# A change to a kernel

A Trainium2 kernel in raw Bass. Each change is traced through the code before it is run; then its result is given, and at the end why.

## The inputs

From the reference program:

~~~python
D_MODEL = 1024
BATCH = 1
SEQ = 256
DEPTH = 2
DEC_BATCH = 8
DEC_SEQ = 8
PAST_LEN = 256
PAGE_SIZE = 128
N_EVEN = (DEPTH + 1) // 2
N_ODD = DEPTH // 2
H_A = 4
DK_A = 128
DV_A = 128
CONV_A = 4
CHUNK_A = 64
QKV_A = H_A * (2 * DK_A + DV_A)
D_B = 512
CONV_B = 3
IN_EVEN = QKV_A + H_A * DV_A + 2 * H_A + 3 * D_B
CAT_EVEN = H_A * DV_A + D_B
H_C = 16
HD_C = 64
BRANCHES = ((128, 1), (512, 4), (2048, 16))
WINDOW_MAX = 2048
BAND_BLK = 128
N_GROUPS = 4
E_PER_GROUP = 8
TOP_K_IN_GROUP = 2
D_EXPERT = 256
EPS = 1e-6
kernel_name = 'hybrid_deltanet_shortconv_dilatedattn_hmoe_step'
~~~

The reference program's inputs, by name, type and shape:

~~~text
x_prompt: float32 [1, 256, 1024]
x_sample: float32 [8, 8, 1024]
state_a_ssm: float32 [1, 8, 4, 128, 128]
state_a_conv: float32 [1, 8, 3, 1536]
state_b_conv: float32 [1, 8, 2, 512]
cache_c_k: float32 [1, 8, 256, 16, 64]
cache_c_v: float32 [1, 8, 256, 16, 64]
c_prompt: float32 [1, 1024]
c_sample: float32 [8, 1024]
w_ada: float32 [2, 1024, 6144]
b_ada: float32 [2, 6144]
norm1: float32 [2, 1024]
norm2: float32 [2, 1024]
norm_f: float32 [1024]
w_in_even: float32 [1, 1024, 3592]
conv_a_w: float32 [1, 4, 1536]
a_log: float32 [1, 4]
dt_bias: float32 [1, 4]
o_gain_a: float32 [1, 128]
conv_b_w: float32 [1, 3, 512]
w_out_even: float32 [1, 1024, 1024]
w_qkv_odd: float32 [1, 1024, 3072]
w_out_odd: float32 [1, 1024, 1024]
w_router_group: float32 [2, 1024, 4]
b_router_group: float32 [2, 4]
w_router_expert: float32 [2, 1024, 32]
b_router_expert: float32 [2, 32]
w_exp_gate: float32 [2, 4, 8, 1024, 256]
w_exp_up: float32 [2, 4, 8, 1024, 256]
w_exp_down: float32 [2, 4, 8, 256, 1024]
~~~

## The kernel

This version passes the check below. Parts that the changes do not touch are left out, as marked.

~~~python
from contextlib import ExitStack
import numpy as np
import concourse.bass as bass
from concourse import mybir
F32 = mybir.dt.float32
F32R = mybir.dt.float32r
I32 = mybir.dt.int32
ALU = mybir.AluOpType
ACT = mybir.ActivationFunctionType
AX = mybir.AxisListType
P = 128
D = 1024
C = D // P
NP_, NS, NB = 256, 64, 8
LS = NS // NB
T = NP_ + NS
TT = [(0, 128), (128, 128), (256, 64)]
NCOND = 1 + NB
# ... lines 19 to 28 left out
SLOTS = 64
# ... lines 30 to 34 left out
PAIRS, QUADS = NG * NE // 2, NG * NE // 4
QS = 4 * SLOTS
# ... lines 37 to 47 left out
    same = (j // LS == i // LS)[:, :NS]
# ... lines 49 to 75 left out
def trunk_program(nc, I, O):
    at, n = {}, 0
    for k, v in constants().items():
        at[k] = (n, n + v.shape[1])
# ... lines 80 to 86 left out
    with ExitStack() as ctx:
        def sb(name, shape, dt=F32):
            return ctx.enter_context(nc.sbuf_tensor(name, shape, dt))
        def sem(name):
            return ctx.enter_context(nc.semaphore(name))
# ... lines 92 to 94 left out
        with nc.sbuf_tensor("hT", [P, C, T], F32) as hT, nc.sbuf_tensor("scratch", [P, C, T], F32) as scratch:
            pass
        with nc.sbuf_tensor("farA", [P, 2, 2, D], F32) as farA:
# ... lines 98 to 101 left out
        mod = sb("mod", [P, 2, 6, C, NCOND])
# ... lines 103 to 111 left out
        combine = [nc.dram_tensor(f"combine{l}", (2 * T, D), F32) for l in range(2)]
        tiny = sb("tiny", [P, 512])
        ARENA = 28080
        with nc.sbuf_tensor("arena", [P, ARENA], F32) as arena:
            pass
        BEFORE_PARTS = 11648
        with ExitStack() as split_parts:
            def part(name, shape, dt=F32R):
# ... lines 120 to 125 left out
        permT = sb("permT", [P, 2, T], F32R)
        with nc.sbuf_tensor("farB", [P, 2, D], F32) as farB:
            pass
        ysB = sb("ysB", [P, 2, D], F32R)
        HG_AT = 5 * D + 6 * QS + 2 * T + 2 * D
        MID_ROW_AT = HG_AT + 2 * C * QS
        sb("above_moe", [P, ARENA - HG_AT])
        def K(name, rows=P):
            a, b = at[name]
            return const[0:rows, a:b]
# ... lines 136 to 228 left out
        EXTRA_AT = [19008, 23104, 14912]
# ... lines 230 to 237 left out
        def ysplit(k):
            return ysA[:, k % 3, :, :] if k % 3 < 2 else ysB[:, :, :]
        def far_rows(k):
            return farA[:, k % 3, 0, :] if k % 3 < 2 else farB[:, 0, :]
        banks = ctx.enter_context(nc.psum_tensor("bank", [P, NBANK * 512], F32))
        bank = [banks[:, 512 * i:512 * i + 512] for i in range(NBANK)]
# ... lines 244 to 537 left out
                tiles(("row", *MID_PAIRS[0]), 1)
# ... lines 539 to 544 left out
                tiles(("row", *MID_PAIRS[1]), 1)
# ... lines 546 to 557 left out
        bank_full = [sem(f"bank_full{i}") for i in range(NBANK)]
# ... lines 559 to 581 left out
        slot_of, load_no, before = {}, {}, {}
# ... lines 583 to 604 left out
        unit_loaded = [sem(f"unit_loaded{i}") for i in range(R + 6)]
# ... lines 606 to 637 left out
        ld_const, ld_rowsM, ld_rows = sem("ld_const"), sem("ld_rowsM"), sem("ld_rows")
        ld_x, ld_small, ld_router1 = sem("ld_x"), sem("ld_small"), sem("ld_router1")
        ld_states, ld_amask = sem("ld_states"), sem("ld_amask")
        sent = sem("sent")
        ktok_sent = sem("ktok_sent")
        NROWSM, NROWS, NSMALL = 6, 4, 8
        half_used = sem("half_used")
        vstep, astep, pstep = sem("vstep"), sem("astep"), sem("pstep")
        y_sent = sem("y_sent")
        dve_results, act_results, pool_results = sem("dve_results"), sem("act_results"), sem("pool_results")
# ... lines 648 to 701 left out
        def result(who, name, ins):
            s, order = ORDER[who]
            assert order[name] == made[who], (who, name, order[name], made[who])
# ... lines 705 to 718 left out
        for pair in MID_PAIRS:
            reads(("row", *pair), ("act", ("row", *pair)))
            reads(("turn", *pair), ("dve", ("mod", *pair)))
# ... lines 722 to 731 left out
        PASS = ("perm", "gathered", "even", "odd", "slot_gate", "gate_taken", "gate_up", "silu", "hid", "turned", "hidT",
                "down", "y_hi", "y_lo", "turned_perm", "permT", "spread", "tmp", "added", "squared", "paired", "summed", "scaled", "y_turned")
        moe = {k: sem(f"moe_{k}") for k in PASS}
        more = [{k: sem(f"more{l}_{k}") for k in PASS + ("next",) + tuple(f"twin{i}" for i in range(NX))} for l in range(2)]
# ... lines 736 to 742 stand in the diff
            for u in range(24):
                unit_tile[ada_unit(l, u)] = tile_of["row", l, u // 2 * 2]
            for b in range(NB):
                unit_tile[cache_unit("K", b)] = tile_of["K", b, 1]
# ... lines 747 to 753 left out
        def wait_slot(sp, n):
            l = 1 if n >= unit_of["moe1"] else 0
            if slot_of[n] >= R and n >= unit_of["moe0"] and (before[n] is None or before[n] < unit_of["moe1"] <= n) \
                    and (l == 0 or slot_of[n] // 2 != 4):
                if l == 0:
                    after(sp, "dve", ("s", 1))
                    if slot_of[n] // 2 == NX - 1:
                        full(sp, out_tile(0, C - 1))
                else:
                    after(sp, "dve", ("sout", NB - 1))
                    after(sp, "act", ("aout", NB - 1))
# ... lines 765 to 767 left out
            for l, name in enumerate(("in", "qkv")):
                if 0 <= n - unit_of[name] < SPLIT_UNITS[l]:
                    after(sp, "dve", ("lo", l, 2 * (n - unit_of[name]) + 1))
                    return
            if n in unit_tile:
                full(sp, unit_tile[n])
# ... lines 774 to 776 left out
            sp.wait_ge(moe["gate_up" if j < 2 else "down"], PAIRS * l + k + 1)
# ... lines 778 to 782 left out
        def ada_half(n):
            l, u = divmod(n, 24)
            half, a = u % 2, 256 * (u - u % 2)
            return I["w_ada"][l].rearrange("(c p) n -> p c n", p=P)[:, NCG * half:NCG * half + NCG, a:a + 512]
# ... lines 787 to 802 left out
        def load_router(eng, l, s):
            for dst, src in ((wr[l][:, :, 0:4], I["w_router_group"][l].rearrange("(c p) n -> p c n", p=P)),
                             (wr[l][:, :, 4:36], I["w_router_expert"][l].rearrange("(c p) n -> p c n", p=P)),
                             (br[l][:, 0:4], I["b_router_group"][l:l + 1].to_broadcast([P, 4])),
                             (br[l][:, 4:36], I["b_router_expert"][l:l + 1].to_broadcast([P, 32]))):
# ... lines 808 to 821 stand in the diff
            AUX_ORDER += [("spread", q - 1, m) for m in range(C) if q] + [("perm", 2 * q), ("perm", 2 * q + 1)]
        AUX_ORDER += [("spread", QUADS - 1, m) for m in range(C)]
        def aux_bank(*at):
            return bank[AUX_BANKS[AUX_ORDER.index(at) % len(AUX_BANKS)]]
# ... lines 826 to 834 left out
        def _(sp):
            def load(n, src, width=256):
                wait_slot(sp, n)
                sp.dma_start(slot(n, width), src).then_inc(unit_loaded[slot_of[n]], 16)
            def load_experts(l, first, end):
                base = unit_of[f"moe{l}"]
                for x in range(first, end):
                    k, j = USER[x]
                    for w, (view, e) in enumerate(expert_parts(k)[2 * j:2 * j + 2]):
                        n = base + 2 * x + w
                        wait_slot(sp, n)
                        sp.dma_start(place_of(n), view[NG * NE * l + e])\
                          .then_inc(unit_loaded[slot_of[n]], 16)
            def load_more(l):
                after(sp, "dve", f"flag{l}")
                S = more[l]
                def load_pair(k):
                    for j, (view, e) in enumerate(expert_parts(k)):
                        sp.dma_start(spare_twin(l, k, j // 2)[:, j % 2, :], view[NG * NE * l + e])\
                          .then_inc(S[f"twin{(3 * k + j // 2) % NX}"], 16)
                v = sp.value_load(flag[:, :], min_val=0, max_val=1)
                with sp.If(v >= 1):
                    sp.wait_ge(moe["down"], PAIRS * (l + 1))
                    for k in range(PAIRS):
                        if k >= 2:
                            sp.wait_ge(S["down"], k - 1)
                        load_pair(k)
                    with sp.Fori(1, PASSES - 1) as i:
                        for k in range(PAIRS):
                            sp.wait_ge(S["down"], PAIRS * i + (k - 1))
                            load_pair(k)
                    sp.wait_ge(S["down"], PAIRS * (PASSES - 1))
            for dst, src in ((rowsM0[0:2], I["norm1"]), (rowsM0[2:4], I["norm2"]),
                             (rowsM0[4:5], I["norm_f"].rearrange("(a d) -> a d", a=1)),
                             (rowsM0[5:17], I["b_ada"].rearrange("l (j d) -> (l j) d", d=D)),
                             (rowsM0[17:18], I["c_prompt"]), (rowsM0[18:26], I["c_sample"])):
                sp.dma_start(dst, src).then_inc(ld_rowsM, 16)
            for l in range(2):
                if l == 0:
# ... lines 874 to 881 left out
                        load(unit_of["out0"] + u, wide(I["w_out_even"][0], 256 * u))
                    load_experts(0, 0, 2)
                    for m, a in MID_PAIRS:
# ... lines 885 to 890 stand in the diff
                        load(cache_unit("K", b), I["cache_c_k"][0, b].rearrange("(p a) h d -> p a (h d)", a=2), D)
                        for u in (HEAD_UNITS + 2 * b, HEAD_UNITS + 2 * b + 1):
                            load(ada_unit(1, u), ada_half(24 + u), 512)
                        load(cache_unit("V", b), I["cache_c_v"][0, b].rearrange("(p a) h d -> p a (h d)", a=2), D)
# ... lines 895 to 898 left out
            for i in (1, 3, 5):
                after(sp, "dve", ("yt", i))
                n = TT[i // 2][1]
                sp.dma_start(y_out(i), ytok[0:n, i // 2, 512:1024]).then_inc(y_sent, 16)
            sp.wait_ge(y_sent, 16 * 6)
        @block.gpsimd
        def _(pool):
            pool_steps = [0]
            def link(ins):
                pool_steps[0] += 1
                ins.then_inc(pstep, 1)
                pool.wait_ge(pstep, pool_steps[0])
            def norm_samples(tag):
                l, j = int(tag[0]), 0 if tag[1] == "1" else 3
                hs, xs = [x[:, :, NP_:T].rearrange("p c (b t) -> p c b t", b=NB) for x in (hT, xT)]
                of_token = rstd[:, NP_:T].rearrange("p (b t) -> p b t", b=NB).unsqueeze(1).to_broadcast([P, C, NB, LS])
                of_row = gainA[:, :, 1:NCOND].unsqueeze(3).to_broadcast([P, C, NB, LS])
                if tag == "01":
                    after(pool, "dve", f"rs{tag}")
                    part = tiny[:, :].rearrange("p (c b t) -> p c b t", c=C, b=NB)
                    link(pool.tensor_tensor(part, xs, of_token, ALU.mult))
                    after(pool, "dve", f"gain{tag}")
                    for i in range(4):
                        of = slice(2 * i, 2 * i + 2)
                        link(pool.tensor_tensor(hs[:, of], part[:, of], of_row[:, of], ALU.mult))
                        result("pool", f"hs{tag}_{i}", pool.tensor_tensor(
                            hs[:, of], hs[:, of], mod[:, l, j, of, 1:NCOND].unsqueeze(3).to_broadcast([P, 2, NB, LS]), ALU.add))
                    return
                else:
                    after(pool, "dve", f"gain{tag}")
                    link(pool.tensor_tensor(hs, xs, of_row, ALU.mult))
                    after(pool, "dve", f"rs{tag}")
                    link(pool.tensor_tensor(hs, hs, of_token, ALU.mult))
                result("pool", f"hs{tag}", pool.tensor_tensor(
                    hs, hs, mod[:, l, j, :, 1:NCOND].unsqueeze(3).to_broadcast([P, C, NB, LS]), ALU.add))
# ... lines 934 to 947 left out
            pool.dma_start(dtb[:, 0, :], I["dt_bias"][0:1].to_broadcast([P, 4])).then_inc(ld_small, 16)
            pool.dma_start(dtb[:, 1, :], I["a_log"][0:1].to_broadcast([P, 4])).then_inc(ld_small, 16)
            with nc.allow_non_contiguous_dma(reason="a column of 128 gains"):
                pool.dma_start(colsO[:, :], I["o_gain_a"].rearrange("a p -> p a")).then_inc(ld_small, 16)
            load_router(pool, 0, ld_small)
            for l in range(2):
                pool.dma_start(combine[l].ap().rearrange("(a p) d -> p a d", p=P),
                               I["amasks"][:, NACONST:NACONST + D].unsqueeze(1).to_broadcast([P, 2 * T // P, D]))\
                    .then_inc(zeroed, 16)
            def first_pass(l):
                for k in range(FAR):
                    pool.wait_ge(moe["gate_taken"], QUADS * l + k // 2 + 1)
                    pool.wait_ge(moe["y_hi"], PAIRS * l + k + 1)
                    pool.wait_ge(moe["y_lo"], PAIRS * l + k + 1)
                    pool.indirect_dma_start(combine[l].ap(), bass.IndirectOffsetOnAxis(rows_of[:, k:k + 1], 0),
# ... lines 963 to 965 left out
                    pool.wait_ge(scattered[b], 16 * SCATTERS[b] * (l + 1))
                pool.wait_ge(moe["gate_up"], PAIRS * l + FAR)
                for t in range(2):
# ... lines 969 to 985 stand in the diff
            pool.tensor_copy(s27[:, :, 0:3], ext[:, :, EP - 3:EP])
            for m in range(12):
                ins = pool.tensor_copy(s27[:, m, 3:27].rearrange("p (b j) -> p b j", b=NB), exts[:, m, :, ES - 3:ES])
# ... lines 989 to 1000 left out
            for h in range(H):
                pool.tensor_copy(kq[:, h, :, 0:LS], samples(cT[:, 4 + h, NP_:T]))
                ins = pool.tensor_copy(kq[:, h, :, LS:2 * LS], samples(qd[:, h, NP_:T]))
# ... lines 1004 to 1006 left out
            for h in range(H):
                last_rows = eG[:, h, NP_ + LS - 1:T:LS]
                result("pool", ("dec", h), pool.tensor_tensor(
                    states[:, :, h, :], states[:, :, h, :], last_rows.unsqueeze(2).to_broadcast([P, NB, P]), ALU.mult))
            after(pool, "act", ("u", 2))
            for h in range(H):
                if h >= 2:
                    full(pool, tile_of["ds", h - 2, 1])
                result("pool", ("ue", h), pool.tensor_tensor(
                    ue[h % 2], uu[0:NS, 2, h, :].unsqueeze(1).to_broadcast([NS, NB, P]),
                    K("batch_rows", NS).unsqueeze(2).to_broadcast([NS, NB, P]), ALU.mult))
# ... lines 1018 to 1039 left out
            for e in range(2):
                for r in range(2):
                    cells = qz[64 * e:64 * e + 64, :, 4 * r:4 * r + 4, 16 * r + 8 * e:16 * r + 8 * e + LS]
                    ins = pool.tensor_copy(cells, qkvT[64 * e:64 * e + 64, 4 * r:4 * r + 4, NP_:T]
# ... lines 1044 to 1046 left out
            result("pool", "qz", pool.tensor_copy(KT[:, :, 256:T], qkvT[:, 8:16, NP_:T]))
# ... lines 1048 to 1066 left out
        def _(pe):
            def I_(n):
                return K("ident")[0:n, 0:n]
# ... lines 1070 to 1080 left out
            def project_split(l, m, k):
                claim(pe, k)
                for c in range(C):
# ... lines 1084 to 1088 left out
                    at = 256 * (c % (C // 2)) + P * (m % 2)
# ... lines 1090 to 1106 left out
            def token_squares(out, c, first, last):
                for t, (a, n) in enumerate(TT):
                    ins = pe.matmul(out[0:n, t:t + 1], scratch[:, c, a:a + n], K("mean"), start=(first and t == 0),
                                    stop=last, skip_group_check=(t > 0))
                return ins
# ... lines 1112 to 1454 left out
            def router(l):
# ... lines 1456 to 1499 left out
                for t, (a, n) in enumerate(TT):
                    ins = pe.matmul(B(k)[:, 96:128], K("one", n).to_broadcast([n, P]), chosen[0:n, t, :], start=(t == 0), stop=(t == 2))
# ... lines 1502 to 1504 left out
                    keep_warm(tile_of[("row", *MID_PAIRS[1])], 1)
                else:
                    keep_warm(tile_of[f"rt{l}"], 3)
            def first_pass(l):
                def gather(q, j):
                    if q or j >= 2:
                        pe.wait_ge(moe["odd" if j % 2 else "even"], 2 * QUADS * l + 2 * q + j // 2)
                    for c in (2 * j, 2 * j + 1):
                        out = bank[5 + j % 2][:, QS * (c % 2):QS * (c % 2) + QS]
# ... lines 1514 to 1554 left out
                def turn(k):
                    pe.wait_ge(moe["hid"], PAIRS * l + k + 1)
                    for f in range(2):
                        ins = pe.transpose(bank[GU_BANKS[k % 2]][:, P * f:P * f + P], hid[:, P * f:P * f + P], I_(P))
                    ins.then_inc(moe["turned"], 1)
                def down(k):
                    x, loaded = expert_twin(l, k, 2)
                    for s, n in loaded:
                        pe.wait_ge(s, n)
                    pe.wait_ge(moe["hidT"], PAIRS * l + k + 1)
# ... lines 1565 to 1576 stand in the diff
                    for t, (a, n) in enumerate(TT):
                        ins = pe.transpose(bank[AUX_BANKS[1 + h]][:, a:a + n],
# ... lines 1579 to 1598 stand in the diff
                        for x in range(2):
                            ins = pe.matmul(bank[AUX_BANKS[m % len(AUX_BANKS)]][:, 0:T],
                                            ysplit(FAR + h)[:, x, P * m:P * m + P], permT[:, h, :],
                                            start=(h == 0 and x == 0), stop=(h == 1 and x == 1))
# ... lines 1603 to 1607 left out
                for k in range(PAIRS):
# ... lines 1609 to 1618 left out
                            slot_gates(q)
                    if k == FAR - 1:
                        for h in range(2):
# ... lines 1622 to 1637 stand in the diff
                        pe.transpose(bank[(5, 2)[t] + m // 4][:, P * (m % 4):P * (m % 4) + P],
                                     yT[:, m, P * t:P * t + P], I_(P))
                for m in range(C):
                    spread(m)
                    if m >= 4 and m % 2 == 0:
                        squares_sum(m // 2 - 2)
                    if l == 1 and m >= 2:
                        turn_y(m - 2)
# ... lines 1646 to 1652 stand in the diff
                        b = aux_bank("spread", QUADS - 1, C - 2 + m // 4)
                        ins = pe.transpose(b[0:NS, P * (m % 4):P * (m % 4) + P], yT[:, m, NP_:T], I_(P))
                    ins.then_inc(S["y_turned"], 1)
            def expert_pass(S, l, i):
                def aux(what, *at):
                    x = AUX_ORDER.index((what, *at))
                    if x >= len(AUX_BANKS):
                        was, *old = AUX_ORDER[x - len(AUX_BANKS)]
                        if was == "spread":
                            pe.wait_ge(S["added"], 8 * QUADS * i + 8 * old[0] + old[1] + 1)
                        else:
                            pe.wait_ge(S["permT"], PAIRS * i + old[0] + 1)
                    return bank[AUX_BANKS[x % len(AUX_BANKS)]]
                def gather(q, j):
                    if q or j >= 2:
                        pe.wait_ge(S["odd" if j % 2 else "even"], 2 * QUADS * i + 2 * q + j // 2)
                    for c in (2 * j, 2 * j + 1):
                        out = bank[5 + j % 2][:, QS * (c % 2):QS * (c % 2) + QS]
# ... lines 1671 to 1702 left out
                def turn(k):
                    pe.wait_ge(S["hid"], PAIRS * i + k + 1)
                    for f in range(2):
                        ins = pe.transpose(bank[0][:, P * f:P * f + P], hid[:, P * f:P * f + P], I_(P))
                    ins.then_inc(S["turned"], 1)
                def down(k):
# ... lines 1709 to 1711 left out
                    if k:
                        pe.wait_ge(S["y_lo"], PAIRS * i + k)
                    for f in range(2):
                        for d in range(2):
                            for w in range(2):
                                rows = slice(SLOTS * w, SLOTS * w + SLOTS)
                                ins = pe.matmul(bank[2 + d][rows, :], hidT[:, P * f + SLOTS * w:P * f + SLOTS * w + SLOTS],
                                                x[:, w, D * f + 512 * d:D * f + 512 * d + 512], start=(f == 0), stop=(f == 1))
                    ins.then_inc(S["down"], 1)
# ... lines 1721 to 1725 left out
                def spread(q, m):
                    if m == 0:
                        pe.wait_ge(S["y_lo"], PAIRS * i + 2 * q + 2)
                        pe.wait_ge(S["permT"], PAIRS * i + 2 * q + 2)
# ... lines 1730 to 1790 left out
        def _(act):
            steps = [0]
            def link(ins):
                steps[0] += 1
                ins.then_inc(astep, 1)
                act.wait_ge(astep, steps[0])
# ... lines 1797 to 1805 left out
            def copy(dst, src):
                return act.activation(dst, src, ACT.Copy)
# ... lines 1808 to 1862 left out
                k = tile_of["row", l, u]
# ... lines 1864 to 1953 left out
                        k = tile_of["P", i[0], t]
# ... lines 1955 to 1974 left out
            def mixer1():
                for m in range(24):
                    k = tile_of["qkv"] + m
                    full(act, k)
                    result("act", ("qkv", m), copy(qkvT[:, m, :], B(k)[:, 0:T]))
                    if m + NH < 24:
                        split_half(1, m + NH)
                for i in range(6):
# ... lines 1983 to 1986 left out
                    result("act", ("ktok", i), copy(dst[:, 512 * (i % 2):512 * (i % 2) + 512], B(k)[0:n, :]))
                for what, *i in steps_of("mixer1", "act"):
# ... lines 1989 to 2000 left out
                    elif what == "apT":
                        k = tile_of["T", n]
# ... lines 2003 to 2005 left out
                        result("act", step, copy(pT, B2(k).rearrange("p (e j) -> p e j", e=2)[:, :, 0:384]))
                    elif what == "aout":
                        k = tile_of["O", n]
                        full(act, k)
                        result("act", step, copy(attnT[:, n, 0:NP_], B(k)[:, 0:NP_]))
                    elif what == "kt":
                        k = tile_of["K", n, i[1]]
                        full(act, k)
                        result("act", step, copy(KT[:, 4 * i[1]:4 * i[1] + 4, 0:256],
# ... lines 2015 to 2018 left out
                    elif what == "spT":
                        k = tile_of["Ts", n]
                        full(act, k)
                        copy(pTS[:, 0:256], B(k)[:, 0:256])
                        result("act", step, copy(pTS[0:NS, 256:384], B(k)[0:NS, 256:384]))
            def first_pass(l):
                def take_gathered(q, j):
# ... lines 2026 to 2028 left out
                    copy(hg[:, q % 2, 2 * j:2 * j + 2, :].rearrange("p c s -> p (c s)"), bank[5][:, :]).then_inc(moe["even"], 1)
# ... lines 2030 to 2036 left out
                for k in range(PAIRS):
# ... lines 2038 to 2041 left out
                    act.wait_ge(moe["turned"], PAIRS * l + k + 1)
                    copy(hidT, bank[GU_BANKS[k % 2]][:, 0:256]).then_inc(moe["hidT"], 1)
                    if k == FAR - 1:
# ... lines 2045 to 2052 stand in the diff
                        copy(ysplit(k)[:, 0, :], banks[:, 1024:2048]).then_inc(moe["y_hi"], 1)
                last_squares(moe, l, l, C * l)
            def last_squares(S, l, i, added):
                act.activation(spare[:, :], K("one"), ACT.Sqrt)
                for m in range(C):
                    act.wait_ge(S["added"], added + m + 1)
                    act.activation(scratch[:, m, :], xT[:, m, :], ACT.Square).then_inc(S["squared"], 1)
                    if l == 1:
                        act.activation(yT[:, m, :], xT[:, m, :], ACT.Copy, scale=cols[:, m, 4:5]).then_inc(S["scaled"], 1)
            def expert_pass(S, l, i):
                def take_gathered(q, j):
# ... lines 2064 to 2066 left out
                    copy(hg[:, q % 2, 2 * j:2 * j + 2, :].rearrange("p c s -> p (c s)"), bank[5][:, :]).then_inc(S["even"], 1)
                for j in (0, 2):
                    take_gathered(0, j)
                for q in range(QUADS):
                    for h in range(2):
# ... lines 2072 to 2077 left out
                        copy(hidT, bank[0][:, 0:256]).then_inc(S["hidT"], 1)
                        if h == 1:
                            for j in range(2):
                                act.wait_ge(S["turned_perm"], PAIRS * i + 2 * q + j + 1)
                                copy(permT[:, j, :], aux_bank("perm", 2 * q + j)[:, 0:T]).then_inc(S["permT"], 1)
                        act.wait_ge(S["down"], PAIRS * i + k + 1)
                        copy(ysplit(k)[:, 0, :], banks[:, 1024:2048]).then_inc(S["y_hi"], 1)
                last_squares(S, l, i, 8 * QUADS * i + 8 * (QUADS - 1))
                act.wait_ge(S["summed"], i + 1)
                if l == 1:
                    act.wait_ge(S["y_turned"], i + 1)
            def experts(l):
                k = tile_of[f"lg{l}"]
                full(act, k)
                copy(logits[:, 0:T], B(k)[0:36, 0:T])
                result("act", f"lg{l}", copy(logits[:, T:], B(k)[0:36, NP_:T]))
                for i in range(6):
                    k = tile_of[f"ht{l}"] + i
                    full(act, k)
                    result("act", (f"ht{l}", i), copy(token_part(htokh[:, :, :], i), by_eighth(B(k)[:, :])))
# ... lines 2098 to 2109 left out
            for what, *i in steps_of("head", "act"):
                if what == "cond":
                    after(act, "dve", ("cols", 0))
                    result("act", ("cond",), act.activation(condT[:, :, 0:NCOND], cols[:, :, 17:26], ACT.Silu))
# ... lines 2114 to 2120 left out
            for l in range(2):
                if l:
                    act.wait_ge(moe["summed"], 1)
# ... lines 2124 to 2132 left out
            act.wait_ge(moe["summed"], 2)
# ... lines 2134 to 2143 left out
        def _(dve):
            steps = [0]
            def link(ins):
                steps[0] += 1
                ins.then_inc(vstep, 1)
                dve.wait_ge(vstep, steps[0])
            def mul(out, a, b):
                return dve.tensor_tensor(out, a, b, ALU.mult)
            def add(out, a, b):
                return dve.tensor_tensor(out, a, b, ALU.add)
            def stt(out, a, s, b, op0, op1, **kw):
                return dve.scalar_tensor_tensor(out, a, s, b, op0, op1, **kw)
# ... lines 2156 to 2332 left out
                        k = tile_of["at", t]
# ... lines 2334 to 2350 left out
                            full(dve, tile_of["P", i[0] // 2, t])
# ... lines 2352 to 2443 left out
                        k = tile_of["S", n]
# ... lines 2445 to 2482 left out
            def router(l):
# ... lines 2484 to 2514 left out
                link(stt(el, oh1, NEG, el, ALU.mult, ALU.add))
                link(first_of(oh2, el, m2, tmp8, topv, 8))
                result("dve", f"rt2{l}", dve.tensor_tensor(rt[:, 300:303], m2, m1, ALU.subtract))
                both = v3(320, 8)
                link(add(both, oh1, oh2))
                for t in range(3):
                    ins = mul(chosen[:, t, :].rearrange("p (g e) -> p g e", g=NG),
                              both[:, t, :].unsqueeze(1).to_broadcast([P, NG, NE]), b3(onehot[:, t, :], NE))
# ... lines 2523 to 2527 left out
                stt(rank, B(k)[:, 0:96].rearrange("p (t n) -> p t n", t=3), 1000.0, chosen, ALU.add, ALU.mult)
# ... lines 2529 to 2531 left out
            def low_part(l, i):
                after(dve, "act", (f"ht{l}", i))
                k = tile_of[f"ht{l}"] + i
                rows, low = (slice(0, P), htokl) if i < 4 else (slice(NS, P), htokh)
                result("dve", (f"hk{l}", i), dve.tensor_tensor(
                    token_part(low[rows], i), by_eighth(B(k)[rows, :]),
                    token_part(htokh[rows], i).bitcast(F32), ALU.subtract))
            def router_gates(l):
# ... lines 2540 to 2546 left out
                link(mul(number, both, b3(K("row"), 8)))
                link(stt(number, oh2, float(T), number, ALU.mult, ALU.add))
                for t in range(3):
                    mul(gates[:, t, NG * NE:].rearrange("p (g e) -> p g e", g=NG),
                        number[:, t, :].unsqueeze(1).to_broadcast([P, NG, NE]), b3(onehot[:, t, :], NE))
# ... lines 2552 to 2554 left out
                link(mul(w1, w1, psum_))
                link(dve.reciprocal(w1, w1))
                link(mul(w2, w1, r_))
                link(mul(oh1, oh1, b3(w1, 8)))
                link(mul(oh2, oh2, b3(w2, 8)))
                link(add(oh1, oh1, oh2))
                for t in range(3):
                    ins = mul(gates[:, t, 0:NG * NE].rearrange("p (g e) -> p g e", g=NG),
                              oh1[:, t, :].unsqueeze(1).to_broadcast([P, NG, NE]), b3(onehot[:, t, :], NE))
                result("dve", f"gates{l}", ins)
                result("dve", f"flag{l}", dve.tensor_scalar(flag[:, :], rt[0:1, 30:31], SLOTS + 0.5, None, ALU.is_gt))
            def slot_table(q):
                for t in range(3):
                    ins = dve.tensor_tensor(perm[:, q % 2, t, :].rearrange("p (e s) -> p e s", e=4),
                                            K("iota")[:, 0:SLOTS].unsqueeze(1).to_broadcast([P, 4, SLOTS]),
                                            b3(rank[:, t, 4 * q:4 * q + 4], SLOTS), ALU.is_equal)
                return ins
            def last_adds(S, i, add_spread):
                def pair_squares(p):
                    dve.wait_ge(S["squared"], C * i + 2 * p + 2)
                    add(scratch[:, 2 * p + 1, :], scratch[:, 2 * p + 1, :], scratch[:, 2 * p, :]).then_inc(S["paired"], 1)
                for m in range(C):
# ... lines 2577 to 2583 stand in the diff
                        dve.wait_ge(moe["slot_gate"], QUADS * l + q - 1)
                    slot_table(q).then_inc(moe["perm"], 1)
                def take_gathered(q, j):
                    dve.wait_ge(moe["gathered"], 4 * QUADS * l + 4 * q + j + 1)
# ... lines 2588 to 2595 left out
                def gated(k):
                    dve.wait_ge(moe["silu"], PAIRS * l + k + 1)
                    dve.wait_ge(moe["gate_taken"], QUADS * l + k // 2 + 1)
                    if k:
                        dve.wait_ge(moe["turned"], PAIRS * l + k)
# ... lines 2601 to 2618 stand in the diff
                    dve.wait_ge(moe["spread"], n)
                    tmp, ins = residual(l, m, bank[AUX_BANKS[m % len(AUX_BANKS)]], 5)
                    ins.then_inc(moe["tmp"], 1)
                    dve.wait_ge(moe["tmp"], n)
                    add(xT[:, m, NP_:T], xT[:, m, NP_:T], tmp).then_inc(moe["added"], 1)
# ... lines 2624 to 2629 left out
                for k in range(PAIRS):
                    gated(k)
                    q, j = gathered_next(k)
                    if q < QUADS:
                        take_gathered(q, j + 1)
                        if j:
                            take_gates(q)
# ... lines 2637 to 2643 stand in the diff
                        dve.tensor_copy(far_rows(k)[:, 512:1024], bank[3][:, :]).then_inc(moe["y_lo"], 1)
                    else:
# ... lines 2646 to 2653 stand in the diff
            def expert_pass(S, l, i):
                def build(q):
                    if q >= 2:
                        dve.wait_ge(S["turned_perm"], PAIRS * i + 2 * q - 2)
# ... lines 2658 to 2667 left out
                def add_spread(q, m):
# ... lines 2669 to 2673 left out
                    add(xT[:, m, NP_:T], xT[:, m, NP_:T], tmp).then_inc(S["added"], 1)
# ... lines 2675 to 2681 left out
                for q in range(QUADS):
                    for h in range(2):
# ... lines 2684 to 2686 left out
                        stt(hid.rearrange("p (f x) -> p x f", f=2), sg.rearrange("p (x f) -> p x f", f=2), gslot[:, k:k + 1],
                            bank[0][:, 256:512].rearrange("p (x f) -> p x f", f=2), ALU.mult, ALU.mult).then_inc(S["hid"], 1)
# ... lines 2689 to 2698 left out
                        dve.wait_ge(S["y_hi"], PAIRS * i + k + 1)
                        dve.tensor_tensor(ysplit(k)[:, 1, :], banks[:, 1024:2048], ysplit(k)[:, 0, :].bitcast(F32),
                                          ALU.subtract).then_inc(S["y_lo"], 1)
# ... lines 2702 to 2712 left out
            for what, *i in steps_of("head", "dve"):
                step = (what, *i)
                if what == "mod":
                    mod_step(*i)
                    continue
# ... lines 2718 to 2789 left out
    ins = {name: nc.dram_tensor(f"in_{name}_dram", a.shape, _mybir.dt.from_np(a.dtype), kind="ExternalInput").ap()
           for name, a in given.items()}
# ... lines 2792 to 2796 left out
~~~

## The check

Each version is built for the chip and then run in the instruction-level simulator with its race detector on. The run must end, and the outputs must be finite and agree with the reference within bounds. A version can fail by a data race, a semaphore race, a deadlock, NaN or inf, wrong values, a read of memory that it has not written, or a refusal by the build. The simulator fills memory that was never written with NaN and refuses most reads of bytes that still belong to an earlier tile. The race detector takes semaphore waits and drains, with what follows from them, as order. Queue order serves between TensorE's matmuls and transposes, except in the row-tile case below; on another engine it does not order a compute instruction's write after an earlier compute instruction's read, whatever the distance. It also counts as data races, when nothing orders them, two engines on one PSUM bank and 32-partition quadrant, reads included; two matmuls from different row tiles of one tiling mode into one bank and quadrant; and two Pool instructions in which different Q7 cores both read or both write the same 16 partitions, the cores being counted from each operand's start partition. A wait on an engine's compute instruction covers its earlier compute instructions. Most reads of SBUF or PSUM bytes last written under another tensor's name are refused, padding included.

## Change 1, to the kernel above

~~~diff
--- before.py
+++ after.py
@@ -736,7 +736,9 @@
         zeroed = sem("zeroed")
         scattered = [sem(f"scattered{i}") for i in range(3)]
         fold_loaded = [sem(f"fold_loaded{i}") for i in range(3)]
-        fold_summed, folded, fold_added = sem("fold_summed"), sem("folded"), sem("fold_added")
+        fold_summed = [sem(f"fold_summed{i}") for i in range(3)]
+        folded, fold_added = sem("folded"), sem("fold_added")
+        half_down, half_hi, half_lo = sem("half_down"), sem("half_hi"), sem("half_lo")
         SCATTERS = [len(range(b, FAR, 3)) for b in range(3)]
         unit_tile = {}
         for l in range(2):
@@ -808,14 +810,18 @@
                 eng.dma_start(dst, src).then_inc(s, 16)
         GU_BANKS = (0, 1)
         GATES_BANK = 7
+        SAMPLE_FOLD_AT = HG_AT + 2 * C * QS
+        assert SAMPLE_FOLD_AT + D <= min(EXTRA_AT)
         fold_rows = [hg[:, 0, :, :].rearrange("p c s -> p (c s)").rearrange("p (x d) -> p x d", x=2),
-                     farA[:, 1, :, :]]
+                     farA[:, 1, :, :],
+                     arena[:, SAMPLE_FOLD_AT:SAMPLE_FOLD_AT + D].rearrange("p (x d) -> p x d", x=2)]
         def buffer_sent(eng, l, k):
             eng.wait_ge(scattered[k % 3], 16 * (SCATTERS[k % 3] * l + k // 3))
         def gathered_next(k):
             return k // 2 + 1, 2 * (k % 2)
         AUX_BANKS = (1, 4, 7)
         GATHER_BANKS = (5, 6)
+        FOLD_BANKS = (GATHER_BANKS, AUX_BANKS[1:])
         logits = scratch[:, :, :].rearrange("p c t -> p (c t)")[0:36, 0:3 * P]
         AUX_ORDER = []
         for q in range(QUADS):
@@ -885,6 +891,8 @@
                         for u in (a, a + 1):
                             load(ada_unit(m, u), ada_half(24 * m + u), 512)
                 else:
+                    for t in range(3):
+                        sp.wait_ge(fold_loaded[t], 64 if t == 2 else 32)
                     for u in range(12):
                         load(unit_of["qkv"] + u, wide(I["w_qkv_odd"][0], 256 * u))
                     for b in range(NB):
@@ -969,17 +977,15 @@
                     for x in range(2):
                         pool.dma_start(fold_rows[t][:, x, :], combine[l].ap()[T * x + P * t:T * x + P * t + P])\
                             .then_inc(fold_loaded[t], 16)
-                for t in range(2):
-                    pool.wait_ge(fold_loaded[t], 32 * (l + 1))
+                for half in range(2):
+                    for x in range(2):
+                        pool.dma_start(fold_rows[2][NS * half:NS * half + NS, x, :],
+                                       combine[l].ap()[T * x + NP_:T * x + T, 512 * half:512 * half + 512])\
+                            .then_inc(fold_loaded[2], 16)
+                for t in (0, 2):
+                    pool.wait_ge(fold_loaded[t], (64 if t == 2 else 32) * (l + 1))
                     pool.tensor_tensor(fold_rows[t][:, 0, :], fold_rows[t][:, 0, :], fold_rows[t][:, 1, :], ALU.add)\
-                        .then_inc(fold_summed, 1)
-                pool.wait_ge(folded, 3 * l + 1)
-                for x in range(2):
-                    pool.dma_start(fold_rows[0][0:NS, x, :], combine[l].ap()[T * x + NP_:T * x + T])\
-                        .then_inc(fold_loaded[2], 16)
-                pool.wait_ge(fold_loaded[2], 32 * (l + 1))
-                pool.tensor_tensor(fold_rows[0][0:NS, 0, :], fold_rows[0][0:NS, 0, :], fold_rows[0][0:NS, 1, :], ALU.add)\
-                    .then_inc(fold_summed, 1)
+                        .then_inc(fold_summed[t], 1)
             after(pool, "act", ("ext", 11))
             s27 = stg.rearrange("p (m r) -> p m r", m=12)
             s18 = stgb.rearrange("p (m r) -> p m r", m=4)
@@ -1565,12 +1571,14 @@
                     if k:
                         pe.wait_ge(moe["y_hi"], PAIRS * l + k)
                         pe.wait_ge(moe["y_lo"], PAIRS * l + k)
-                    for f in range(2):
-                        for d in range(2):
+                    for d in range(2):
+                        for f in range(2):
                             for w in range(2):
                                 rows = slice(SLOTS * w, SLOTS * w + SLOTS)
                                 ins = pe.matmul(bank[2 + d][rows, :], hidT[:, P * f + SLOTS * w:P * f + SLOTS * w + SLOTS],
                                                 x[:, w, D * f + 512 * d:D * f + 512 * d + 512], start=(f == 0), stop=(f == 1))
+                        if d == 0 and k == PAIRS - 1:
+                            ins.then_inc(half_down, 1)
                     ins.then_inc(moe["down"], 1)
                 def turn_perm(h):
                     pe.wait_ge(moe["gate_taken"], QUADS * (l + 1))
@@ -1579,20 +1587,32 @@
                                            perm[0:n, (QUADS - 1) % 2, t, P * h:P * h + P].bitcast(F32), I_(n))
                     ins.then_inc(moe["turned_perm"], 1)
                 def fold(t):
-                    pe.wait_ge(fold_summed, 3 * l + t + 1)
-                    if t:
-                        pe.wait_ge(fold_added, 3 * l + t)
+                    pe.wait_ge(fold_summed[t], l + 1)
+                    if t == 1:
+                        pe.wait_ge(moe["permT"], 2 * (l + 1))
+                    if t == 2:
+                        pe.wait_ge(fold_added, 3 * l + 1)
                     for m in range(C):
+                        at = NS * (m // 4)
                         if t < 2:
-                            ins = pe.transpose(bank[5 + m // 4][:, P * (m % 4):P * (m % 4) + P],
+                            ins = pe.transpose(bank[FOLD_BANKS[t][m // 4]][:, P * (m % 4):P * (m % 4) + P],
                                                fold_rows[t][:, 0, P * m:P * m + P], I_(P))
-                            continue
-                        ins = pe.transpose(bank[5][:, NS * m:NS * m + NS], fold_rows[0][0:NS, 0, P * m:P * m + P], I_(NS))
+                        else:
+                            ins = pe.transpose(bank[FOLD_BANKS[0][m // 4]][:, NS * (m % 4):NS * (m % 4) + NS],
+                                               fold_rows[2][at:at + NS, 0, P * (m % 4):P * (m % 4) + P],
+                                               K("ident")[at:at + NS, at:at + NS])
+                        if m == C // 2 - 1:
+                            ins.then_inc(folded, 1)
                     ins.then_inc(folded, 1)
                 def spread(m):
                     if m == 0:
+                        pe.wait_ge(moe["y_lo"], PAIRS * l + PAIRS - 1)
+                        pe.wait_ge(half_lo, l + 1)
+                        pe.wait_ge(moe["permT"], 2 * (l + 1))
+                    if m == 1:
+                        pe.wait_ge(fold_added, 3 * l + 2)
+                    if m == 4:
                         pe.wait_ge(moe["y_lo"], PAIRS * (l + 1))
-                        pe.wait_ge(moe["permT"], 2 * (l + 1))
                     if m >= len(AUX_BANKS):
                         pe.wait_ge(moe["added"], C * l + m - len(AUX_BANKS) + 1)
                     for h in range(2):
@@ -1622,16 +1642,19 @@
                             turn_perm(h)
                     if k == PAIRS - 1:
                         fold(0)
+                        fold(1)
                     down(k)
-                fold(1)
                 fold(2)
                 last_spread(moe, l, l, spread)
             def last_spread(S, l, i, spread):
                 def squares_sum(p):
-                    pe.wait_ge(S["paired"], C // 2 * i + p + 1)
-                    ins = token_squares(bank[0], 2 * p + 1, p == 0, p == C // 2 - 1)
-                    if p == C // 2 - 1:
-                        ins.then_inc(S["summed"], 1)
+                    pe.wait_ge(S["paired"], (C // 2 - 1) * i + p + 1)
+                    token_squares(bank[0], 2 * p + 1, p == 0, False)
+                def last_two_squares():
+                    for c in (C - 2, C - 1):
+                        pe.wait_ge(S["squared"], C * i + c + 1)
+                        ins = token_squares(bank[0], c, False, c == C - 1)
+                    ins.then_inc(S["summed"], 1)
                 def turn_y(m):
                     pe.wait_ge(S["scaled"], C * (0 if S is moe else i) + m + 1)
                     for t in range(2):
@@ -1646,7 +1669,7 @@
                 squares_sum(C // 2 - 2)
                 if l == 1:
                     turn_y(C - 2)
-                squares_sum(C // 2 - 1)
+                last_two_squares()
                 if l == 1:
                     turn_y(C - 1)
                     for m in range(C):
@@ -2045,8 +2068,14 @@
                         for h in range(2):
                             act.wait_ge(moe["turned_perm"], 2 * l + h + 1)
                             copy(permT[:, h, :], bank[AUX_BANKS[1 + h]][:, 0:T]).then_inc(moe["permT"], 1)
+                    buffer_sent(act, l, k)
+                    if k == PAIRS - 1:
+                        act.wait_ge(half_down, l + 1)
+                        copy(ysplit(k)[:, 0, 0:512], bank[2][:, :]).then_inc(half_hi, 1)
+                        act.wait_ge(moe["down"], PAIRS * l + k + 1)
+                        copy(ysplit(k)[:, 0, 512:1024], bank[3][:, :]).then_inc(moe["y_hi"], 1)
+                        continue
                     act.wait_ge(moe["down"], PAIRS * l + k + 1)
-                    buffer_sent(act, l, k)
                     if k < FAR:
                         copy(far_rows(k)[:, 0:512], bank[2][:, :]).then_inc(moe["y_hi"], 1)
                     else:
@@ -2577,7 +2606,6 @@
                     add_spread(m)
                     if m >= 2 and m % 2 == 0:
                         pair_squares(m // 2 - 1)
-                pair_squares(C // 2 - 1)
             def first_pass(l):
                 def build(q):
                     if q >= 2:
@@ -2601,18 +2629,26 @@
                     stt(hid.rearrange("p (f x) -> p x f", f=2), sg.rearrange("p (x f) -> p x f", f=2), gslot[:, k:k + 1],
                         bank[GU_BANKS[k % 2]][:, 256:512].rearrange("p (x f) -> p x f", f=2), ALU.mult, ALU.mult)\
                         .then_inc(moe["hid"], 1)
+                def sum_fold(t):
+                    dve.wait_ge(fold_loaded[t], 32 * (l + 1))
+                    add(fold_rows[t][:, 0, :], fold_rows[t][:, 0, :], fold_rows[t][:, 1, :]).then_inc(fold_summed[t], 1)
                 def add_fold(t):
-                    dve.wait_ge(folded, 3 * l + t + 1)
                     if t < 2:
                         for m in range(C):
+                            if m % 4 == 0:
+                                dve.wait_ge(folded, 6 * l + 2 * t + m // 4 + 1)
                             x = xT[:, m, P * t:P * t + P]
-                            ins = stt(x, bank[5 + m // 4][:, P * (m % 4):P * (m % 4) + P], mod[:, l, 5, m, 0:1], x,
-                                      ALU.mult, ALU.add)
+                            ins = stt(x, bank[FOLD_BANKS[t][m // 4]][:, P * (m % 4):P * (m % 4) + P],
+                                      mod[:, l, 5, m, 0:1], x, ALU.mult, ALU.add)
                         ins.then_inc(fold_added, 1)
                         return
                     part = tiny[:, :].rearrange("p (c b t) -> p c b t", c=C, b=NB)
-                    link(mul(part, bank[5][:, :].rearrange("p (c b t) -> p c b t", c=C, b=NB),
-                             mod[:, l, 5, :, 1:NCOND].unsqueeze(3).to_broadcast([P, C, NB, LS])))
+                    for half in range(2):
+                        dve.wait_ge(folded, 6 * l + 5 + half)
+                        of = slice(4 * half, 4 * half + 4)
+                        ins = mul(part[:, of], bank[FOLD_BANKS[0][half]][:, 0:4 * NS].rearrange("p (c b t) -> p c b t", c=4, b=NB),
+                                  mod[:, l, 5, of, 1:NCOND].unsqueeze(3).to_broadcast([P, 4, NB, LS]))
+                    link(ins)
                     add(xT[:, :, NP_:T], xT[:, :, NP_:T], tiny[:, :].rearrange("p (c t) -> p c t", c=C)).then_inc(fold_added, 1)
                 def add_spread(m):
                     n = C * l + m + 1
@@ -2637,7 +2673,17 @@
                             if q + 1 < QUADS:
                                 build(q + 1)
                     if k == PAIRS - 1:
+                        sum_fold(1)
                         add_fold(0)
+                        add_fold(1)
+                        y = ysplit(k)
+                        dve.wait_ge(half_hi, l + 1)
+                        dve.tensor_tensor(y[:, 1, 0:512], bank[2][:, :], y[:, 0, 0:512].bitcast(F32),
+                                          ALU.subtract).then_inc(half_lo, 1)
+                        dve.wait_ge(moe["y_hi"], PAIRS * l + k + 1)
+                        dve.tensor_tensor(y[:, 1, 512:1024], bank[3][:, :], y[:, 0, 512:1024].bitcast(F32),
+                                          ALU.subtract).then_inc(moe["y_lo"], 1)
+                        continue
                     dve.wait_ge(moe["down"], PAIRS * l + k + 1)
                     if k < FAR:
                         buffer_sent(dve, l, k)
@@ -2646,8 +2692,7 @@
                         dve.wait_ge(moe["y_hi"], PAIRS * l + k + 1)
                         dve.tensor_tensor(ysplit(k)[:, 1, :], banks[:, 1024:2048], ysplit(k)[:, 0, :].bitcast(F32),
                                           ALU.subtract).then_inc(moe["y_lo"], 1)
-                for t in (1, 2):
-                    add_fold(t)
+                add_fold(2)
                 dve.wait_ge(fold_added, 3 * (l + 1))
                 last_adds(moe, l, add_spread)
                 dve.wait_ge(moe["added"], C * (l + 1))
~~~

### Trace

1. The hunks in order.
   - Semaphores: `fold_summed` becomes three; `half_down`, `half_hi` and `half_lo` are new.
   - Buffers: `fold_rows[2]` is arena columns from `SAMPLE_FOLD_AT`, and `FOLD_BANKS` is ((5,6),(4,7)).
   - SP waits on `fold_loaded` before the qkv loads.
   - Pool loads the sample rows as four DMAs and sums t=0 and t=2.
   - PE `down` iterates d outside f and raises `half_down` on the last pair.
   - PE `fold` gets new banks and waits, `spread` gets new waits, and fold(1) moves before the last `down`.
   - The last two squares are summed by PE without a pairing; DVE drops the fourth `pair_squares`.
   - ACT evacuates the last pair in halves.
   - DVE gains `sum_fold(1)`, half waits in `add_fold`, and split low parts.

2. Space of `fold_rows[2]`. QS=256, so HG_AT = 5120+1536+640+2048 = 9344, and adding 2·8·256 gives 13440. The end is 14464, not above min(EXTRA_AT)=14912, so the assert holds. The columns begin at MID_ROW_AT. Could mid rows still be live? The last of their tiles belong to the layer 0 router: `keep_warm(tile_of[("row", *MID_PAIRS[1])], 1)` stands there. Pool's loads wait for `moe["gate_up"]` at 14, and PE reaches that after its router work. The lines that write and turn the mid rows are left out, as are the other arena views and any output DMA leaving this range; printed lines show no live user.

3. Sample loads. For half=0, partitions 0..63 receive columns 0..511; for half=1, partitions 64..127 receive 512..1023; x picks the copy. Four DMAs give 64 per layer, and Pool waits `64*(l+1)` for t=2. Every byte of the [128, 2, 512] sum is written under the arena view before it is read. Pool's operands are all in SBUF starting at partition 0, so core assignment is constant. The scattered waits precede the reads of `combine`.

4. SP waits 32, 32, 64. Could layer 1 increments meet them? Layer 1's first pass needs expert units that SP loads after these waits, so those increments are ordered later. Could SP block layer 0? The layer 0 loads come earlier in the `for l` loop, and its folds need nothing from layer 1. Neither a semaphore race nor a cycle.

5. Row 1's sum. `sum_fold(1)` waits `fold_loaded[1]` at 32(l+1), adds, and raises `fold_summed[1]`; PE waits l+1. farA slot 1 carried k=1,4,7,10,13; all its scatters are waited before Pool reloads it. Pair 14 uses ysB and pair 15 uses ysA slot 0, so slot 1 is idle.

6. Does moving fold(1) before down(15) create a cycle? PE fold(1) needs DVE `sum_fold(1)`, which follows gated(15). That needs `silu` 16 and `turned` 15. After fold in PE's program only down(15), fold(2) and last_spread remain, so gate_up(15) and turn(14) were issued before it, whatever their place in the omitted lines. DVE sums row 1 before waiting in `add_fold(0)`, so fold(1) does not wait for DVE past fold(0). ACT's half copy waits for down(15), not the reverse. Pool needs only pairs up to 13. No cycle.

7. `folded` counts. Each fold increments after m=3 and after m=7: two per fold, six per layer. DVE waits 6l+1, +2 for t=0; +3, +4 for t=1; 6l+5, +6 for t=2. Reading bank 5 while PE fills bank 6 is two banks; likewise 4 and 7.

8. Bank 4 and 7 reuse. turn_perm wrote them; fold(1) waits `permT` 2(l+1), so ACT's copies are done, and turn_perm itself waited `gate_taken`. spread(1), on bank 4, waits `fold_added` 3l+2, raised after add_fold(1), and it covers bank 7 for spread(2). spread(0) uses bank 1: pair 15's DVE and ACT reads precede `hidT`, then down(15), then `half_lo`. Banks 5,6 for fold(2) wait `fold_added` 3l+1, after add_fold(0).

9. Row tiles. fold(2) for m≥4 reads partitions 64..127 with ident[64:128, 64:128], a 64-row transpose from another row tile than m<4. The Trainium skill's PSUM page calls two row tiles of one tiling mode into one bank and quadrant, unordered, a collision. Here m<4 writes bank 5 and m≥4 bank 6, so that is kept apart. The data match: m=4 reads local columns 0..127 of the upper half, global 512..639. DVE reads 256 columns of each bank into four c groups.

10. `down` reordered: for each bank, f=0 w=0,1 then f=1 w=0,1. The two w groups occupy different quadrant pairs, so a start clears only its own bits. Each product keeps its start and stop. `half_down` fires on bank 2's last matmul.

11. Half evacuation. ACT reads bank 2 after `half_down` while PE writes bank 3. DVE reads bank 2 after `half_hi`, while ACT may read bank 3 after `down`. DVE reads bank 3 after `y_hi`. spread(0..3) use columns 0..511, covered by `half_lo` and, for pair 14, y_lo 16l+15; spread(4) waits y_lo 16(l+1). ACT still issues `buffer_sent` before writing ysA slot 0: 16(5l+5), all five scatters of slot 0.

12. turn_y in layer 1 writes banks 5 and 2 from m=0, issued after spread(2), before the full y_lo wait. Does it hit bank 2 while read? `half_lo`, waited in spread(0), covers both readers of bank 2. Bank 3 is first written at m=4, after spread(6). Bank 5 was read by add_fold(2), which precedes every `added`, hence `scaled`.

13. Squares. DVE pairs at m=2,4,6, three per pass, and PE waits 3i+1..3i+3. Channels 6 and 7 wait `squared` 8i+7 and 8i+8. The first start is p=0 and the only stop is c=7; all eight channels enter once. The same helpers serve `more`, with i per pass. The dropped DVE wait on `squared` 8(i+1) also ordered ACT's xT reads before later DVE writes; a following expert pass has DVE wait on later ACT outputs, and the norm goes through `summed`, itself after both squares.

14. `tiny` in add_fold(2): two disjoint multiplications, then `link` on the last covers both before the add. The closing `fold_added` 3(l+1) orders xT before the spreads.

15. Forecast: no fault emerges from printed lines. The riskiest access is the DMA into arena columns 13440..14463, bounded by the assert and Pool's `gate_up` wait, with the omitted users of that range as the remaining doubt; the next is spread(1) over fold(1)'s bank 4, closed by `pe.wait_ge(fold_added, 3 * l + 2)`. A pass is expected.

Verdict before the run: it passes the check (chance of passing: 77 in 100).

### Result

The version passed the check.

## Why change 1 passed

A near version failed with a data race:

~~~text
PsumBankConflict: PSUM bank conflict (core 0): PE WRITE(bank) and the earlier PE WRITE(bank) both use PSUM bank 5, partitions 0-31, and nothing orders them: the earlier instruction is PE instruction #2106 and engine PE is only synchronized with PE instructions through #2086. PSUM collision: two Tensor Engine matmuls from different row tiles (stationary operands at SBUF partitions 0 and 64, tiling mode 64x128) write the same PSUM bank quadrant (partitions 0-127 and 0-127) without ordering. The PE array runs different row tiles of one tiling mode concurrently; on trn2 this is NRT error 1004 (PSUM_COLLISION) at 4 or more fp32 columns per matmul and silently wrong sums at 1-2 columns.
[cut]
~~~

From that version to this one:

~~~diff
--- before.py
+++ after.py
@@ -1599,5 +1599,5 @@
                                                fold_rows[t][:, 0, P * m:P * m + P], I_(P))
                         else:
-                            ins = pe.transpose(bank[FOLD_BANKS[0][0]][:, NS * m:NS * m + NS],
+                            ins = pe.transpose(bank[FOLD_BANKS[0][m // 4]][:, NS * (m % 4):NS * (m % 4) + NS],
                                                fold_rows[2][at:at + NS, 0, P * (m % 4):P * (m % 4) + P],
                                                K("ident")[at:at + NS, at:at + NS])
@@ -2643,8 +2643,11 @@
                         ins.then_inc(fold_added, 1)
                         return
-                    dve.wait_ge(folded, 6 * l + 6)
                     part = tiny[:, :].rearrange("p (c b t) -> p c b t", c=C, b=NB)
-                    link(mul(part, bank[FOLD_BANKS[0][0]][:, :].rearrange("p (c b t) -> p c b t", c=C, b=NB),
-                             mod[:, l, 5, :, 1:NCOND].unsqueeze(3).to_broadcast([P, C, NB, LS])))
+                    for half in range(2):
+                        dve.wait_ge(folded, 6 * l + 5 + half)
+                        of = slice(4 * half, 4 * half + 4)
+                        ins = mul(part[:, of], bank[FOLD_BANKS[0][half]][:, 0:4 * NS].rearrange("p (c b t) -> p c b t", c=4, b=NB),
+                                  mod[:, l, 5, of, 1:NCOND].unsqueeze(3).to_broadcast([P, 4, NB, LS]))
+                    link(ins)
                     add(xT[:, :, NP_:T], xT[:, :, NP_:T], tiny[:, :].rearrange("p (c t) -> p c t", c=C)).then_inc(fold_added, 1)
                 def add_spread(m):
~~~

The riskiest place is `fold(2)`. The four sample DMAs now put columns 0..511 on partitions 0-63 and 512..1023 on partitions 64-127. The transposes for m = 0..3 therefore read from row tile 0, and those for m = 4..7 from row tile 64, through `at = NS * (m // 4)`.

The check's rule, repeated by the message and by the Trainium skill's PSUM page, is that different row tiles of one tiling mode may not write one bank and quadrant unordered. Queue order does not serve there.

The line that holds is `bank[FOLD_BANKS[0][m // 4]][:, NS * (m % 4):NS * (m % 4) + NS]`. It sends tile 0 to bank 5 and tile 64 to bank 6. DVE follows with `bank[FOLD_BANKS[0][half]][:, 0:4 * NS]`, after `folded` reaches 6l+5 and 6l+6.

The near version wrote all eight transposes to `bank[FOLD_BANKS[0][0]]`, which is bank 5. Its message names bank 5, stationary operands at partitions 0 and 64, and tiling mode 64x128, which match m < 4 against m >= 4. The columns were disjoint, but the rule counts bank and quadrant.

Reuse is closed too. `fold_added` 3l+1 guards banks 5 and 6 before `fold(2)`. `fold_added` 3l+2 guards banks 4 and 7 before `spread(1)`.

On a chip. No chip run of this version is shown, and a pass in the simulator leaves that open.

The trace in hindsight. The forecast was right, and step 9 decided it: it found the two row tiles and the banks 5 and 6 that part them, the near version's fault.

Recounted: 9344, 13440 and 14464 against 14912; `folded` six per layer; three pairings per pass; `buffer_sent` at 16(5l+5).

Steps 2, 5, 6 and 11 use 14 far pairs. `FAR` is not printed, though `ysplit(FAR + h)` for two pairs out of 16 suggests it. Step 2 rested on left-out users of the arena range, step 6 partly on unprinted placement of `gate_up` and `turn`, and step 13 on unprinted later waits. The pass settles these for the simulator only, and only on the paths that this run took.

To carry over. When a change moves part of a transpose's or matmul's input to another start partition, check which row tile each instruction then uses. Check also that different row tiles of one tiling mode write different PSUM banks or quadrants, or are ordered by a wait or an explicit drain, even where their columns are disjoint.
